# A change to a kernel

A Trainium2 kernel in raw Bass. Each change is traced through the code before it is run; then its result is given, and at the end why.

## The inputs

From the reference program:

~~~python
D_MODEL = 1024
BATCH = 1
SEQ = 256
DEPTH = 2
N_MEM = 256
N_MIXERS = 2
D_MIX = D_MODEL
XA_HEADS = 4
XA_HEAD_DIM = D_MODEL // 16
D_XA = XA_HEADS * XA_HEAD_DIM
D_TOK = D_MIX - D_XA
CONV_WIDTH = 3
ML_HEADS = 4
ML_HEAD_DIM = D_TOK // ML_HEADS
ML_CHUNK = 64
QK_CONV_WIDTH = 4
D_FF = 256 * int(math.ceil(8 * D_MODEL / 3 / 256))
LN_EPS = 1e-5
DEEPNORM_ALPHA = (2.0 * DEPTH) ** 0.25
DEEPNORM_BETA = (8.0 * DEPTH) ** -0.25
N_CONV_LAYERS = (DEPTH + 1) // 2
N_MLSTM_LAYERS = DEPTH // 2
D_IN_CONV = 3 * D_TOK + D_XA
D_IN_MLSTM = 4 * D_TOK + 2 * ML_HEADS + D_XA
DEPTH_2 = 1
CHUNK = 64
MAX_STREAM_CHUNKS = 64
POOL_WINDOWS = (2, 4, 8, 16)
POOL_GROUPS = len(POOL_WINDOWS)
D_POOL = D_MODEL // 2
POOL_GW = D_POOL // POOL_GROUPS
D_CONV = D_MODEL // 2
CONV_WIDTH_2 = 31
N_HEADS = 8
QK_NOPE = 64
QK_ROPE = 32
V_HEAD = 64
Q_LORA = 384
KV_LORA = 256
ROPE_THETA = 10000.0
Q_BLOCK = 128
N_BRANCH = 3
OFF_CONV = D_POOL
OFF_Q = OFF_CONV + 2 * D_CONV
N_EXPERTS = 16
def setup_inputs(seed=0):
    out = dict(first_inputs(seed))
    for name, value in second_inputs(seed + 1).items():
        if name != "x":
            out[name + "_2"] = value
    return out
def setup_inputs(seed=0):
    import zlib
    import numpy as np
    out = dict(_drawn_inputs(seed))
    spreads = {}
    factors = {'head_norm_g': 4.162,
     'b_gate_2': 2.727,
     'conv_b_2': 3.393,
     'conv_ln_g_2': 3.398,
     'conv_ln_b_2': 8.0,
     'q_norm_g_2': 8.0,
     'kv_norm_g_2': 4.369,
     'ln2_b_2': 2.796,
     'pool_scale_2': 5.841}
    for name, (base, spread) in spreads.items():
        noise = np.random.default_rng([zlib.crc32(name.encode()), seed]).standard_normal(out[name].shape)
        drawn = base * np.exp(spread * noise) if base else spread * noise
        out[name] = jnp.asarray(drawn.astype(out[name].dtype))
    for name, factor in factors.items():
        out[name] = (out[name] * factor).astype(out[name].dtype)
    return out
~~~

## The kernel

This version passes the check below. Parts that the changes do not touch are left out, as marked.

~~~python
import collections
import math
from contextlib import ExitStack
import numpy as np
import concourse.bass as bass
from concourse import mybir
from concourse.alu_op_type import AluOpType as ALU
D = 1024
T = 256
FF = 2816
NEXP = 16
NG = 4
# ... lines 13 to 17 left out
TILE = 2048
# ... lines 19 to 22 left out
    def ffn(gate, up, down, gi, ui, di, chunks, up0, late=None):
# ... lines 24 to 33 left out
    def rows(name, idx, blocks, n0, n1, step=2):
# ... lines 35 to 44 left out
    tiles.append(("w_in_conv", (0,), 0, 8, 2304, 2560))
    for j in range(3):
        for part in (1, 2, 0):
            n = 768 * part + 256 * j
            tiles.append(("w_in_conv", (0,), 0, 8, n, n + 256))
# ... lines 50 to 58 left out
        for part in range(2):
# ... lines 60 to 66 left out
        for part in range(2):
            n = 512 + 512 * part + 256 * j
            tiles.append(("w_in_2", (0,), 0, 8, n, n + 256))
# ... lines 70 to 76 left out
            tiles.append(("w_in_2", (0,), 0, 8, n, n + 256))
# ... lines 78 to 106 left out
RANKED = NEXP - FIXED
HALVES = [[(0, 64, q), (64, 128, q + 1)] for q in (0, 2, 5, 7, 9)]
PIECES = HALVES + [[(32 * i, 32 * i + 32, 4) for i in range(3)] + [(96, 128, 11)], [(32 * i, 32 * i + 32, 12 + i) for i in range(4)]]
# ... lines 110 to 116 stand in the diff
def job_columns(n):
    return sorted({q for _, _, q in PIECES[n]})
# ... lines 119 to 127 left out
    for p0, p1, q in PIECES[n]:
# ... lines 129 to 154 left out
class Signal:
    def __init__(self, sem, step=1):
        self.sem, self.step, self.value, self.after, self.dry = sem, step, 0, {}, True
    def up(self, *events):
        self.value += self.step
        for event in events:
            self.after[event] = self.value
        return self.sem, self.step
    def at(self, *event):
        return self.sem, self.after.get(event, self.step) if self.dry else self.after[event]
    def now(self):
        return self.sem, max(self.value, self.step)
    def mark(self, *event):
        self.after[event] = self.value
    def knows(self, *event):
        return event in self.after
# ... lines 171 to 174 left out
    def wait_ge(self, sem, value):
        if self.met.get(id(sem), 0) < value:
            self.e.wait_ge(sem, value)
            self.met[id(sem)] = value
# ... lines 179 to 212 left out
def blocks(ap, n):
    return ap.rearrange("p (b n) -> p b n", n=n)
# ... lines 215 to 223 left out
    def __init__(self, ar, at=0):
        self.ar, self.at = ar, at
    def take(self, n):
        self.at += n
        assert self.at <= AR, self.at
        return self.ar[:, self.at - n:self.at]
def program(nc, A, out):
# ... lines 231 to 234 left out
    with ctx:
        def sb(name, shape, dt=f32):
            return ctx.enter_context(nc.sbuf_tensor(name, shape, dt))
        def sem(name):
            return ctx.enter_context(nc.semaphore(name))
# ... lines 240 to 248 left out
        xe = nc.alloc_sbuf_tensor_at("xe", [128, 2, 8, T], f32, offset=xs_at)
        xhi, xlo = xs[:, 0, :, :], xs[:, 1, :, :]
# ... lines 251 to 258 stand in the diff
        kT = sb("kT", [128, 2, 2, T])
        vm = sb("vm", [128, 2, 2, T])
        rsum = sb("rsum", [128, 2, 2])
# ... lines 262 to 264 left out
        rstd = sb("rstd", [128, 2])
# ... lines 266 to 269 left out
        tsel = sb("tsel", [128, 2, T], f32r)
# ... lines 271 to 277 left out
        gbv = gb[:, :, :].rearrange("p a d -> p (a d)")
        pe, act, dve, pool = [Signal(sem(n)) for n in ("s_pe", "s_act", "s_dve", "s_pool")]
        whi_made, wlo_made = Signal(sem("s_whi")), Signal(sem("s_wlo"))
        pe2, act2, dve2 = [Signal(sem(n)) for n in ("o_pe", "o_act", "o_dve")]
        whi_made2, wlo_made2 = Signal(sem("o_whi")), Signal(sem("o_wlo"))
        main = Pass(pe, act, dve, whi_made, wlo_made)
# ... lines 284 to 297 stand in the diff
        for t in tiles:
            offs.append(offs[-1] + 128 * tile_width(t))
        main_tiles = len(tiles)
# ... lines 301 to 303 left out
        etiles = [expert_tiles(v == 0) for v in range(PASSES)]
# ... lines 305 to 309 left out
        def i_slot(v, i):
            g = eplace[v, i]
            return WSLOTS + ONCE.index(g) if g in ONCE else turn_of[g] % WSLOTS
        place = {}
# ... lines 314 to 327 left out
        class Memory:
            def __init__(self, arena, qT, pbuf):
                self.qT, self.pbuf = qT, pbuf.rearrange("p (h t n) -> p h t n", h=4, t=2)
                self.pT = [arena.take(2 * T).rearrange("p (m n) -> p m n", m=2) for _ in range(2)]
# ... lines 332 to 338 stand in the diff
        cwt = P("conv_w").rearrange("p (b w) -> p b w", w=3)
        arena = Arena(ar)
# ... lines 341 to 360 left out
        mem_of = (m0, m1)
        gin = ar[:, 0:2 * D]
        arena = Arena(ar)
# ... lines 364 to 367 left out
        hfl = hf[:, :, :, :].rearrange("p a b n -> p (a b n)")
# ... lines 369 to 375 left out
# ... lines 376 to 382 stand in the diff
# ... lines 383 to 397 left out
        sq = zc[:, :, 0:256]
# ... lines 399 to 403 left out
        wslots = [ar[:, 2 * D + TILE * i:2 * D + TILE * (i + 1)] for i in range(3)]
        wslots += [raw[(m4 + i) % NR][:, :] for i in range(2)] + held(m4) + [raw[(m4 + 2 + i) % NR][:, :] for i in range(2)]
        wslots += held(m4 + 1) + held(m4 + 2) + held(m4 + 3)
# ... lines 407 to 413 stand in the diff
# ... lines 414 to 430 left out
        key, rank = arena.take(RANKED), arena.take(RANKED)
# ... lines 432 to 452 left out
        y_hi, y_lo = [z[:, :, :, :].rearrange("p s b n -> p (s b n)") for z in (hhi, hlo)]
# ... lines 454 to 469 left out
        def tensor(e):
# ... lines 471 to 473 left out
            def mm(o, l, rr, start, stop):
                return e.matmul(o, l, rr, start=start, stop=stop)
            def tr(o, i, n):
                return e.transpose(o, i, ident[0:n, 0:n])
            class Tile:
                def __init__(self, name, n0=None, made=wlo_made):
                    self.i = i = st["tile"]
                    t = tiles[i]
                    assert t[0] == name and (n0 is None or t[4] == n0), (t, name, n0)
                    st["tile"] += 1
                    self.kb, self.k0, self.n, self.made, self.cuts = t[3] - t[2], t[2], t[5] - t[4], made, part_cuts(t)
                    self.hi, self.lo = tile_views(i)
                def wait(self, k):
                    need.wait_ge(*self.made.at(self.i, sum(k >= c for c in self.cuts[1:])))
                def used(self):
                    return ("tile", self.i)
            def claim(b, *key):
                if b in holder:
                    need.wait_ge(*emptied(holder[b]))
                holder[b] = key
                place[key] = bank_t[b]
                return bank_t[b]
            def bank(*key):
                st["bank"] += 1
                return claim((st["bank"] - 1) % 4, *key)
            def x_rows(n, t=None):
                def wait(k):
                    if n == 0:
                        need.wait_ge(*dve.at("xT", 0, k // 2))
                        return
                    for t_ in range(2) if t is None else [t]:
                        need.wait_ge(*dve.at("xT", n, k // 4, t_))
                return wait
# ... lines 507 to 515 left out
            def pair(key, w, hi, lo, wait, m=128):
                b = bank(*key)
                for j in range(w.n // m):
                    ins = cols(b[0:m, 256 * j:256 * j + 256], w, m * j, m, hi, lo, wait)
                ins.then_inc(*pe.up(("bank", key), w.used()))
            def parted(key, w, wait):
                for j in range(2):
                    b = bank(*key, j)
                    for k in range(w.kb):
                        w.wait(k)
                        wait(k)
                        wh, wl = w.hi[:, k, 128 * j:128 * j + 128], w.lo[:, k, 128 * j:128 * j + 128]
                        if k:
                            mm(b[:, 256:512], wl, xhi[:, k, :], False, False)
                        ins = mm(b[:, :], wh, xs[:, :, k, :], k == 0, k == w.kb - 1)
                        if k == 0:
                            mm(b[:, 256:512], wl, xhi[:, k, :], False, False)
                    ins.then_inc(*pe.up(("bank", (*key, j)), *([w.used()] if j else [])))
# ... lines 534 to 609 left out
                def down(w, t, c, done=()):
                    s = c % 2
                    rows_of(w, t, hhi[:, s, :, :], hlo[:, s, :, :], 0, outs(t), c == 0, c == CHUNKS - 1,
                            lambda k: need.wait_ge(*dve.at("hlo", f, c)), done)
# ... lines 614 to 649 left out
            def memory_values(l, amid):
                w, b = Tile("w_kv_mem", 256), bank("values", l)
                for t in range(2):
                    rows_of(w, t, mhi, mlo, 0, [(b[:, 256 * t:256 * t + 256], 0, 256)], True, True, mem_ready(l),
                            [[("bank", ("values", l)), w.used()]] if t else (), amid if t else ())
            def score(l, h):
# ... lines 656 to 662 stand in the diff
# ... lines 663 to 670 left out
            def values(l, pair):
# ... lines 672 to 678 left out
                ins.then_inc(*pe.up(("value", l, pair), *([("bank", ("mixedT", l))] if pair else [])))
# ... lines 680 to 692 stand in the diff
                ins = cols(b[0:36, 0:256], w, 0, 36, xhi, xlo, x_rows(4))
                ins.then_inc(*pe.up(("bank", ("gates",)), w.used()))
# ... lines 695 to 778 left out
            for j, w in enumerate(latents["w"]):
                rows_of(w, 0, xhi, xlo, w.k0, [(latents["y"][i][:, 0:c1 - c0], c0, c1) for i, (c0, c1) in enumerate(latent)], j == 0, False,
                        x_rows(6, 0), (), [(1, lambda: turn_x(6, 1, 0))] if j else ())
# ... lines 782 to 790 stand in the diff
                    for f, (i, k) in enumerate(blks):
# ... lines 792 to 977 left out
# ... lines 978 to 987 stand in the diff
# ... lines 988 to 1007 left out
                def up(n, j):
                    if j == 0:
                        claim(4 + 2 * (n % 2), "egate", v, n)
                        claim(5 + 2 * (n % 2), "eup", v, n)
                    out = [place["egate", v, n], place["eup", v, n]]
                    c0 = group_at(n)
                    ws = [(p0, p1, weights_in(n, q, j)) for p0, p1, q in PIECES[n]]
                    need.wait_ge(*s.act.at("gx", v, group_of(n), j))
                    for k in (2 * j, 2 * j + 1):
                        for z in range(2):
                            for p0, p1, w in ws:
                                ins = mm(out[z][p0:p1, :], gathered(group_of(n))[:, k, c0 + p0:c0 + p1], w[:, k % 2, 512 * z:512 * z + 512], k == 0, k == 7)
                    ins.then_inc(*s.pe.up(("used", v, n, j), *([("up", v, n)] if j == 3 else [])))
# ... lines 1021 to 1026 left out
                def columns(n):
                    b = bank("pbc", v, n)
                    need.wait_ge(*pool.at("sel16"))
                    need.wait_ge(*(s.dve.at("posvT", v) if v else dve.at("empty", ("placesT",))))
# ... lines 1031 to 1067 stand in the diff
                gather(0)
# ... lines 1069 to 1075 left out
                gather(1)
# ... lines 1077 to 1083 stand in the diff
                up(1, 1)
# ... lines 1085 to 1088 left out
                for n in range(2, JOBS + 1):
# ... lines 1090 to 1094 left out
                    if n % 2 == 0 and n + 1 < JOBS:
# ... lines 1096 to 1110 stand in the diff
            reg = e.alloc_register("flag_pe")
# ... lines 1112 to 1120 left out
        def scalar(e):
            need = Need(e)
            def took(key):
                return ("empty", key)
            def copy(o, i, **k):
                return e.activation(o, i, ACT.Copy, **k)
            def round_tile(i):
# ... lines 1128 to 1131 left out
                for n in range(len(part_cuts(t)) - 1):
# ... lines 1133 to 1137 left out
                    copy(whi[i % NS][:, c0:c1], raw_t[slot[i]][:, c0:c1]).then_inc(*made.up((i, n)))
            w = Stream(round_tile, main_tiles)
            def from_bank(key, o, i, *events, **k):
                need.wait_ge(*pe.at("bank", key))
# ... lines 1142 to 1147 stand in the diff
                    e.activation(hf[:, 0, t, :], place["open", f, t][:, 0:256], ACT.Silu).then_inc(*act.up(("opensilu", f, t)))
            def open_turn(f):
                need.wait_ge(*pe.at("bank", ("openT", f)))
                copy(hhi[:, 0, :, :], blocks(place["openT", f][:, :], 256)).then_inc(*act.up(("hhi", f, 0, 0)))
# ... lines 1152 to 1192 left out
            def load_gb(n, k):
                e.dma_start(gbv, A["ln"][k:k + 1, :].broadcast_to((128, 2 * D))).then_inc(*gb_in.up(("gb", n)))
# ... lines 1195 to 1209 left out
            def memory_values(l, between=lambda: None):
                w.tile(1)
                between()
# ... lines 1213 to 1219 stand in the diff
                for t in range(2):
# ... lines 1221 to 1230 left out
            def conv_mixer():
# ... lines 1232 to 1234 left out
                for j in range(3):
# ... lines 1236 to 1246 stand in the diff
# ... lines 1247 to 1377 left out
            for t in range(2):
                need.wait_ge(*pe.at("y", "latent", t, 1))
                for i, wdt in ((0, 384), (1, 256)):
                    if t or i:
                        need.wait_ge(*act.at("squares", t if i else 0, 0 if i else 1))
                    e.activation(junk[:, 0:wdt], place["y", "latent", 2 * t + i][:, 0:wdt], ACT.Square,
# ... lines 1384 to 1395 stand in the diff
                    for f, (i, k) in enumerate(blks):
# ... lines 1397 to 1520 left out
            e.activation(aff, blocks(place["router",][:, 0:32], 16), ACT.Sigmoid).then_inc(*act.up(("aff",), took(("router",))))
# ... lines 1522 to 1528 stand in the diff
# ... lines 1529 to 1539 left out
                def turn_h(n):
                    need.wait_ge(*s.pe.at("bank", ("hT", v, n)))
                    if n > 1:
                        need.wait_ge(*s.pe.at("bank", ("ey", v, n - 2, 1)))
                    copy(hTb[:, n % 2, :, :], blocks(place["hT", v, n][:, :], 128)).then_inc(*s.act.up(took(("hT", v, n)), ("hT", v, n)))
                def take(n, i):
# ... lines 1546 to 1551 stand in the diff
# ... lines 1552 to 1594 left out
        def vector(e):
            need = Need(e)
            def took(key):
                return ("empty", key)
# ... lines 1599 to 1611 left out
            def rest(lo, src, hi, event, scale=None):
# ... lines 1613 to 1615 left out
                return e.scalar_tensor_tensor(out=lo, in0=src, scalar=scale, in1=hi.bitcast(f32), op0=ALU.mult, op1=ALU.subtract)
# ... lines 1617 to 1622 stand in the diff
# ... lines 1623 to 1645 left out
                        then(e.tensor_tensor(corr[j], corr[j], place["up", f, c, j][:, 0:256], ALU.add), took(("up", f, c, j)))
# ... lines 1647 to 1673 left out
            def centre(n, t, gbt, loaded):
                need.wait_ge(*loaded)
                need.wait_ge(*dve.at("nmu", n, t))
                e.scalar_tensor_tensor(out=x[:, t, :], in0=r[:, t, :], scalar=nmu[:, t:t + 1], in1=gbt[:, 0:D], op0=ALU.add,
                                       op1=ALU.mult).then_inc(*dve.up(("centred", n, t)))
# ... lines 1679 to 1764 left out
            def finish(l):
                rest(mlo[:, 6:8, :], blocks(place["mixedT", l][:, :], 256), mhi[:, 6:8, :],
# ... lines 1767 to 1783 stand in the diff
                        blk = 2 * j + f
                        e.tensor_scalar(cacc[q][:, f, :], cz[q][:, f, 2:258], cwt[:, blk, 2:3], None,
                                        ALU.mult).then_inc(*dve.up(("cacc", j, f)))
                    for s in range(2):
                        for f in range(2):
                            blk = 2 * j + f
                            need.wait_ge(*dve.at("cacc", j, f))
# ... lines 1791 to 1800 stand in the diff
# ... lines 1801 to 1939 left out
            def conv_some(n):
                for _ in range(min(n, len(taps))):
# ... lines 1942 to 1949 left out
# ... lines 1950 to 1960 stand in the diff
                    hi, lo = (mhi[:, 4 + k, :], mlo[:, 4 + k, :]) if i == 0 else (hhi[:, 0, k, :], hlo[:, 0, k, :])
                    rest(lo, place["latentT", n][:, 256 * f:256 * f + 256], hi, ("lathi", i, k),
# ... lines 1963 to 1972 stand in the diff
# ... lines 1973 to 2049 left out
            e.tensor_tensor(ca, ca, place["rstd",][:, 0:256].unsqueeze(1).to_broadcast([128, 4, 256]),
                            ALU.mult).then_inc(*dve.up(("normed",), took(("rstd",))))
# ... lines 2052 to 2143 left out
                        e.tensor_scalar(flag[:, 1:2].bitcast(i32), flag[:, 0:1], 0.5, None, ALU.is_gt).then_inc(*dve.up(("flag",)))
# ... lines 2145 to 2151 stand in the diff
                    if v:
# ... lines 2153 to 2185 left out
                def take(n, i):
                    need.wait_ge(*s.act.at("yhi", v, n, i))
                    c0, c1 = 512 * i, 512 * i + 512
                    e.tensor_tensor(y_lo[:, c0:c1], place["ey", v, n, i][:, :], y_hi[:, c0:c1].bitcast(f32),
                                    ALU.subtract).then_inc(*s.dve.up(("ysplit", v, n, i), took(("ey", v, n, i))))
# ... lines 2191 to 2206 left out
                            ins = e.tensor_tensor(xa, xa, place["back", v, n, i, t][:, :], ALU.add)
                        else:
                            ins = e.scalar_tensor_tensor(out=xa, in0=xa, scalar=ALPHA2, in1=place["back", v, n, i, t][:, :], op0=ALU.mult, op1=ALU.add)
# ... lines 2210 to 2253 left out
                for n in part:
# ... lines 2255 to 2262 left out
# ... lines 2263 to 2268 stand in the diff
# ... lines 2269 to 2278 left out
# ... lines 2279 to 2293 stand in the diff
                for t in range(2):
                    centre(8, t, gbv, gb_in.at("gb", 7))
                    variance(8, t)
                for t in range(2):
                    scaled(8, t, gbv)
# ... lines 2299 to 2305 stand in the diff
                for t in range(2):
                    for n in range(2):
                        xa = half_of(x, t, n)
                        e.tensor_tensor(xa, xa, place["back", 0, JOBS - 1, n, t][:, :],
                                        ALU.add).then_inc(*dve2.up(("added", t), took(("back", 0, JOBS - 1, n, t))))
                for v in range(1, PASSES):
                    experts(v, over)
# ... lines 2313 to 2322 stand in the diff
            def then(ins, *events):
                ins.then_inc(*pool.up(*events))
                need.wait_ge(*pool.now())
            def rstd_of(n, t):
                need.wait_ge(*dve.at("ve", n, t))
                e.tensor_tensor(rstd[:, t:t + 1], ve[:, t:t + 1], mhalf[:, 0:1], ALU.pow).then_inc(*pool.up(("rstd", n, t)))
# ... lines 2329 to 2331 left out
# ... lines 2332 to 2338 stand in the diff
# ... lines 2339 to 2423 left out
        def sync(e):
            need = Need(e)
            def load(i, c0=0, c1=None, landed=None):
                w = tile_width(tiles[i])
                src = A["ws"][offs[i]:offs[i] + 128 * w].rearrange("(p c) -> p c", c=w)
                c1 = w if c1 is None else c1
                if prior[i] is not None:
# ... lines 2431 to 2449 stand in the diff
                elif wslot_after[turn_of[g]] is None:
                    need.wait_ge(*pe.at("bank", ("rstd",)))
# ... lines 2452 to 2463 left out
                else:
                    if j == 0:
                        need.wait_ge(*dve.at("rows"))
# ... lines 2467 to 2473 stand in the diff
                e.dma_start(xTr[:, 2 * n:2 * n + 2, :], blocks(A["xT"][:, :], T)[:, 2 * n:2 * n + 2, :]).then_inc(*xT_in[n].up(("xT",)))
# ... lines 2475 to 2479 left out
            for i in range(NR, main_tiles):
# ... lines 2481 to 2495 left out
                if i == out2_0:
                    need.wait_ge(*pe.at("bank", ("mean",)))
# ... lines 2498 to 2507 stand in the diff
# ... lines 2508 to 2520 left out
            for t in range(2):
                for h in range(2):
                    need.wait_ge(*dve.at("x", 8, t, h))
                    e.dma_start(half_of(ov, t, h), half_of(x, t, h)).then_inc(*out_in.up(("out", t, h)))
            need.wait_ge(*out_in.at("out", 1, 1))
        for engine in (tensor, scalar, vector, gpsimd, sync):
# ... lines 2527 to 2532 stand in the diff
                sync(e)
            @block.scalar
            def _(e):
# ... lines 2536 to 2553 left out
def lay_out(inputs):
# ... lines 2555 to 2561 left out
    for name, idx, k0, k1, n0, n1 in weight_tiles():
        w = a[name][idx] if idx else a[name]
# ... lines 2564 to 2571 stand in the diff
# ... lines 2572 to 2594 left out
    ln = np.stack([np.concatenate([p, q]) for p, q in zip(g, b)])
# ... lines 2596 to 2619 left out
~~~

## The check

Each version is built for the chip and then run in the instruction-level simulator with its race detector on. The run must end, and the outputs must be finite and agree with the reference within bounds. A version can fail by a data race, a semaphore race, a deadlock, NaN or inf, wrong values, a read of memory that it has not written, or a refusal by the build. The simulator fills memory that was never written with NaN and refuses most reads of bytes that still belong to an earlier tile.

## Change 1, to the kernel above

~~~diff
--- before.py
+++ after.py
@@ -110,7 +110,8 @@
 ROOM = 4 * [64] + [96] + 6 * [64] + 5 * [32]
 JOBS, PASSES = len(PIECES), 4
 WSLOTS = 15
-ONCE = (0, 8)
+LATE = (2 * 512, 3 * 512, 4 * 512)
+ONCE = (0, 8, 12, 17)
 EROWS = 768
 def halved(v, n, j):
     return (v, n, j) == (0, JOBS - 1, 5)
@@ -251,8 +252,10 @@
         mhi = sb("mhi", [128, 8, T], f32r)
         mlo = sb("mlo", [128, 8, T], f32r)
         hf = sb("hf", [128, 2, 2, T])
+        hs_at = -(-nc.sbuf_base // 32) * 32
         hhi = sb("hhi", [128, 2, 2, T], f32r)
         hlo = sb("hlo", [128, 2, 2, T], f32r)
+        hs = nc.alloc_sbuf_tensor_at("hs", [128, TILE], f32, offset=hs_at)
         gb = sb("gb", [128, 2, D])
         par = sb("par", [128, NPAR])
         brow = sb("brow", [128, 24])
@@ -284,14 +287,14 @@
         over = Pass(pe2, act2, dve2, whi_made2, wlo_made2)
         raw_in = [Signal(sem(f"s_raw{i}"), 16) for i in range(NR)]
         slot_in = [Signal(sem(f"s_slot{i}"), 16) for i in range(WSLOTS + len(ONCE))]
-        late_in = [Signal(sem(f"s_late{i}"), 16) for i in range(4)]
+        late_in = [[Signal(sem(f"s_late{k}{i}"), 16) for i in range(4)] for k in range(2)]
         par_in, brow_in, pos_in, x_in, mem_in, p_in, gb_in, gbin_in, hn_in, out_in = [
             Signal(sem(n), 16) for n in ("s_par", "s_brow", "s_pos", "s_x", "s_mem", "s_p", "s_gb", "s_gbin", "s_hn", "s_out")]
         xT_in = [Signal(sem(f"s_xT{q}"), 16) for q in range(4)]
         piece_in = [[Signal(sem(f"s_piece{i}{q}"), 16) for q in range(4)] for i in range(2)]
         means_in = Signal(sem("s_means"), 16)
         router_in = Signal(sem("s_router"), 16)
-        every = [pe, act, dve, pool, whi_made, wlo_made, pe2, act2, dve2, whi_made2, wlo_made2, *raw_in, *slot_in, *late_in, *xT_in, *piece_in[0], *piece_in[1],
+        every = [pe, act, dve, pool, whi_made, wlo_made, pe2, act2, dve2, whi_made2, wlo_made2, *raw_in, *slot_in, *late_in[0], *late_in[1], *xT_in, *piece_in[0], *piece_in[1],
                  par_in, brow_in, pos_in, x_in, mem_in, p_in, gb_in, gbin_in, hn_in, out_in, means_in, router_in]
         tiles = weight_tiles()
         offs = [0]
@@ -332,7 +335,7 @@
                 self.mx, self.sm, self.ri = arena.take(8), arena.take(8), arena.take(8)
         arena = Arena(ar)
         qT0 = arena.take(2 * T).rearrange("p (b n) -> p b n", b=2)
-        cb = arena.take(2 * T)
+        cb, c2, c0 = [blocks(arena.take(2 * T), 256) for _ in range(3)]
         cz = [arena.take(2 * 258).rearrange("p (b n) -> p b n", b=2) for _ in range(2)]
         cacc = [arena.take(2 * T).rearrange("p (b n) -> p b n", b=2) for _ in range(2)]
         m0 = Memory(arena, qT0, arena.take(8 * T))
@@ -376,7 +379,7 @@
         roped = wt2.rearrange("p (s t h n) -> p s t h n", s=4, t=2, h=8)
         zc = arena.take(4 * 286).rearrange("p (b n) -> p b n", b=4)
         ca = kT[:, :, :, :].rearrange("p a b n -> p (a b) n")
-        sg = hfl[:, 0:512]
+        sg, sg0 = hfl[:, 0:512], hfl[:, 512:1024]
         dwt = P("conv_dw").rearrange("p (b w) -> p b w", w=31)
         more = arena.take(2 * T)
         qf = arena.take(2 * 768).rearrange("p (t h n) -> p t h n", t=2, h=8)
@@ -407,7 +410,7 @@
         wslot_after = [None] * 3 + [("raw", m4), ("raw", m4 + 1)] + [("tile", m4)] * 2 + [("raw", m4 + 2), ("raw", m4 + 3)]
         wslot_after += [("tile", m4 + 1 + i) for i in range(3) for h in range(2)]
         assert len(wslots) == len(wslot_after) == WSLOTS
-        wslots += [xe[:, 0, :, :].rearrange("p b n -> p (b n)"), r[:, :, :].rearrange("p t d -> p (t d)")]
+        wslots += [xe[:, 0, :, :].rearrange("p b n -> p (b n)"), r[:, :, :].rearrange("p t d -> p (t d)"), hs[:, :], gbv]
         arena = Arena(ar, 2 * D + 3 * TILE)
         sel16 = vm[:, :, :, :].rearrange("p a b n -> p (a b n)")[0:16].rearrange("p (q n) -> p q n", n=64)
         hTb = kT[:, :, :, :].rearrange("p a b n -> p a (b n)").rearrange("p a (k n) -> p a k n", n=128)
@@ -656,7 +659,7 @@
                 b = bank("score", l, h)
                 s, blk = 64 * (h % 2), h // 2
                 qT = mem_of[l].qT
-                need.wait_ge(*act.at("query", l))
+                need.wait_ge(*(act.at("query", 1) if l else dve.at("summed", "q", 0, 1)))
                 need.wait_ge(*act.at("values", l))
                 for t in range(2):
                     ins = mm(b[:, 256 * t:256 * t + 256], qT[s:s + 64, blk, 128 * t:128 * t + 128], kT[s:s + 64, l, blk, :], True, True)
@@ -680,13 +683,13 @@
             def mix_ready(l):
                 return lambda j, k: need.wait_ge(*dve.at("mix", l, j))
             def conv_mixer():
-                pair(("q", 0), Tile("w_in_conv", 2304), xhi, xlo, x_rows(1))
+                parted(("q", 0), Tile("w_in_conv", 2304), x_rows(1))
                 steps = [lambda: (score(0, 0), score(0, 1)), lambda: (score(0, 2), score(0, 3)), lambda: turn(0, 0),
                          lambda: turn(0, 1), lambda: (values(0, 0), turn(0, 2)), lambda: turn(0, 3), lambda: values(0, 1),
                          lambda: None, lambda: None]
                 for j in range(3):
                     for i, part in enumerate((1, 2, 0)):
-                        pair(("conv", part, j), Tile("w_in_conv", 768 * part + 256 * j), xhi, xlo, x_rows(1))
+                        parted(("conv", part, j), Tile("w_in_conv", 768 * part + 256 * j), x_rows(1))
                         steps.pop(0)()
             def mlstm_mixer():
                 w, b = Tile("w_gates", 0), bank("gates")
@@ -782,9 +785,9 @@
             turn_x(6, 1, 1)
             big_rows("latent", "w_in_2", 4, xhi, xlo, lambda j, k: x_rows(6)(k), latent, opened=latents)
             def glu(j, between=lambda: None):
-                pair(("glu", 0, j), Tile("w_in_2", 512 + 256 * j), xhi, xlo, x_rows(6))
+                parted(("glu", 0, j), Tile("w_in_2", 512 + 256 * j), x_rows(6))
                 between()
-                pair(("glu", 1, j), Tile("w_in_2", 1024 + 256 * j), xhi, xlo, x_rows(6))
+                parted(("glu", 1, j), Tile("w_in_2", 1024 + 256 * j), x_rows(6))
             def latents_turned():
                 for n, blks in enumerate(LATENT_BANKS):
                     b = claim((4, 6, 5)[n], "latentT", n)
@@ -978,10 +981,10 @@
             def experts(v, s):
                 def job(n):
                     return JOBS * v + n
-                def weights_in(n, q, j):
+                def weights_in(n, q, j, width=D):
                     i = enumber[v][n, q, j]
                     need.wait_ge(*slot_in[i_slot(v, i)].at("we", v, i))
-                    return blocks(wslots[i_slot(v, i)], D)
+                    return blocks(wslots[i_slot(v, i)], width)
                 def gather(G):
                     need.wait_ge(*s.dve.at("pick", v, G))
                     for t in range(2):
@@ -1031,37 +1034,36 @@
                     for p0, p1, q in PIECES[n]:
                         ins = mm(b[p0:p1, 0:256], sel16[:, q, 0:p1 - p0], posvT if v else posT, True, True)
                     ins.then_inc(*s.pe.up(("bank", ("pbc", v, n))))
-                def down(n):
-                    y = [bank("ey", v, n, i) for i in range(2)]
+                def down(n, i):
+                    b, j = bank("ey", v, n, i), 4 + i
                     need.wait_ge(*s.act.at("hT", v, n))
-                    for j in (4, 5):
-                        ws = [(p0, p1, weights_in(n, q, j)) for p0, p1, q in PIECES[n]]
-                        if halved(v, n, j):
-                            for k in (2, 3):
-                                for c, q in enumerate(job_columns(n)) if k == 3 else ():
-                                    need.wait_ge(*late_in[c].at("late", q))
-                                for i in range(2):
-                                    for p0, p1, w in ws:
-                                        ins = mm(y[i][p0:p1, :], hTb[:, n % 2, k, p0:p1], w[:, k % 2, 512 * i:512 * i + 512], False, k == 3)
-                                    if k == 3:
-                                        ins.then_inc(*s.pe.up(("bank", ("ey", v, n, i)), *([("used", v, n, j)] if i else [])))
-                            continue
-                        for i in range(2):
-                            for k in (2 * j - 8, 2 * j - 7):
-                                for p0, p1, w in ws:
-                                    ins = mm(y[i][p0:p1, :], hTb[:, n % 2, k, p0:p1], w[:, k % 2, 512 * i:512 * i + 512], k == 0, k == 3)
-                            done = ([("bank", ("ey", v, n, i))] if j == 5 else []) + ([("used", v, n, j)] if i else [])
-                            if done:
-                                ins.then_inc(*s.pe.up(*done))
+                    ws = [(p0, p1, q, weights_in(n, q, j, 512)) for p0, p1, q in PIECES[n]]
+                    for k in range(4):
+                        if halved(v, n, j) and k > 1:
+                            for c, q in enumerate(job_columns(n)):
+                                need.wait_ge(*late_in[k - 2][c].at("late", k - 2, q))
+                        for p0, p1, q, w in ws:
+                            ins = mm(b[p0:p1, :], hTb[:, n % 2, k, p0:p1], w[:, k, :], k == 0, k == 3)
+                    ins.then_inc(*s.pe.up(("bank", ("ey", v, n, i)), ("used", v, n, j)))
                 def scatter(n, i):
                     need.wait_ge(*s.dve.at("T", v, n))
                     need.wait_ge(*s.dve.at("ysplit", v, n, i))
                     for t in range(2):
-                        key = ("back", v, n, i, t)
-                        b = claim(4 + 2 * t + i, *key) if n == JOBS - 1 else bank(*key)
+                        b = bank("back", v, n, i, t)
                         mm(b[:, :], tsel[:, n % 2, 128 * t:128 * t + 128], y_hi[:, 512 * i:512 * i + 512], True, False)
                         ins = mm(b[:, :], tsel[:, n % 2, 128 * t:128 * t + 128], y_lo[:, 512 * i:512 * i + 512], False, True)
-                        ins.then_inc(*s.pe.up(key))
+                        ins.then_inc(*s.pe.up(("back", v, n, i, t)))
+                def scatter_last(n, i):
+                    for t in range(2):
+                        claim(4 + 2 * t + i, "back", v, n, i, t)
+                    need.wait_ge(*s.dve.at("T", v, n))
+                    need.wait_ge(*s.act.at("yhi", v, n, i))
+                    for t in range(2):
+                        mm(place["back", v, n, i, t][:, :], tsel[:, n % 2, 128 * t:128 * t + 128], y_hi[:, 512 * i:512 * i + 512], True, False)
+                    need.wait_ge(*s.dve.at("ysplit", v, n, i))
+                    for t in range(2):
+                        ins = mm(place["back", v, n, i, t][:, :], tsel[:, n % 2, 128 * t:128 * t + 128], y_lo[:, 512 * i:512 * i + 512], False, True)
+                        ins.then_inc(*s.pe.up(("back", v, n, i, t)))
                 def gate(c):
                     for t in range(2 if v == 0 else 0):
                         gate_part(c, t)
@@ -1077,7 +1079,8 @@
                 turn_h(0)
                 weighted(1)
                 columns(0)
-                down(0)
+                for i in range(2):
+                    down(0, i)
                 if v == 0:
                     gate_part(0, 1)
                 up(1, 0)
@@ -1096,15 +1099,18 @@
                         gather(group_of(n + 1))
                         weighted(group_of(n + 1))
                     columns(n - 1)
-                    down(n - 1)
+                    for i in range(2):
+                        down(n - 1, i)
+                        if n == JOBS:
+                            scatter_last(n - 1, i)
+                    if n == JOBS:
+                        break
                     if n in GATE_AT:
                         gate(GATE_AT[n])
-                    if n < JOBS:
-                        up(n, 2)
+                    up(n, 2)
                     for i in range(2):
                         scatter(n - 1, i)
-                    if n < JOBS:
-                        up(n, 3)
+                    up(n, 3)
             experts(0, main)
             pe.mark("end")
             need.wait_ge(*dve.at("flag"))
@@ -1142,6 +1148,10 @@
                 copy(o, i(place[key]), **k).then_inc(*act.up(took(key), *events))
             def flat(b):
                 return b[:, :]
+            def second_halves(o, *key):
+                for j in range(2):
+                    need.wait_ge(*pe.at("bank", (*key, j)))
+                    copy(o[:, j, :], place[(*key, j)][:, 256:512]).then_inc(*act.up(("half", *key, j)))
             def open_silu(f):
                 for t in range(2):
                     need.wait_ge(*pe.at("bank", ("open", f, t)))
@@ -1213,7 +1223,10 @@
                 from_bank(("values", l), vm[:, l, :, :].rearrange("p b n -> p (b n)"), flat, ("values", l))
             def query(l):
                 w.tile()
-                from_bank(("q", l), mem_of[l].qT.rearrange("p b n -> p (b n)"), flat, ("query", l))
+                if l:
+                    from_bank(("q", l), mem_of[l].qT.rearrange("p b n -> p (b n)"), flat, ("query", l))
+                else:
+                    second_halves(mem_of[l].qT, "q", l)
             def score(l, h):
                 m = mem_of[l]
                 need.wait_ge(*dve.at("mx", l, h))
@@ -1236,11 +1249,13 @@
                     w.tile()
                     if j:
                         need.wait_ge(*dve.at("mix", 0, j))
-                    from_bank(("conv", 1, j), cb, flat, ("cb", j))
+                    second_halves(cb, "conv", 1, j)
                     steps.pop(0)()
                     w.tile()
+                    second_halves(c2, "conv", 2, j)
                     steps.pop(0)()
                     w.tile()
+                    second_halves(c0, "conv", 0, j)
                     steps.pop(0)()
                     need.wait_ge(*dve.at("gated", j))
                     copy(mhi[:, 2 * j:2 * j + 2, :], cacc[j % 2]).then_inc(*act.up(("mixhi", 0, 1 + j)))
@@ -1384,12 +1399,13 @@
                                  accum_out=ss[:, 2 * t + i:2 * t + i + 1]).then_inc(*act.up(("squares", t, i)))
             def glu(j, between=lambda: None):
                 w.tile()
+                need.wait_ge(*(dve.at("zc", 0) if j else act.at("squares", 1, 1)))
+                second_halves(blocks(sg0, 256), "glu", 0, j)
                 between()
                 w.tile()
-                need.wait_ge(*pe.at("bank", ("glu", 1, j)))
-                if j:
-                    need.wait_ge(*dve.at("zc", 0))
-                e.activation(sg, place["glu", 1, j][:, :], ACT.Sigmoid).then_inc(*act.up(("sg", j), took(("glu", 1, j))))
+                second_halves(blocks(sg, 256), "glu", 1, j)
+                need.wait_ge(*dve.at("summed", "glu", 1, j, 1))
+                e.activation(sg, sg, ACT.Sigmoid).then_inc(*act.up(("sg", j)))
             def latents_turned():
                 for n, blks in enumerate(LATENT_BANKS):
                     need.wait_ge(*pe.at("bank", ("latentT", n)))
@@ -1522,7 +1538,6 @@
             embedded(1, 0)
             embedded(1, 1)
             normed(7)
-            load_gb(7, 8)
             def experts(v, s):
                 def gather(G):
                     w_ = 128 * len(group_jobs(G))
@@ -1546,6 +1561,8 @@
                     need.wait_ge(*s.pe.at("bank", ("ey", v, n, i)))
                     if n:
                         need.wait_ge(*s.pe.at("back", v, n - 1, i, 1))
+                    if (v, n, i) == (0, 0, 0):
+                        need.wait_ge(*pe.at("used", 0, 0, 5))
                     copy(y_hi[:, 512 * i:512 * i + 512], place["ey", v, n, i][:, :]).then_inc(*s.act.up(("yhi", v, n, i)))
                 def gate(c):
                     if v == 0:
@@ -1617,6 +1634,11 @@
             def then(ins, *events):
                 ins.then_inc(*dve.up(*events))
                 need.wait_ge(*dve.now())
+            def summed(o, *key):
+                for j in range(2):
+                    need.wait_ge(*act.at("half", *key, j))
+                    e.tensor_tensor(o[:, j, :], o[:, j, :], place[(*key, j)][:, 0:256], ALU.add).then_inc(
+                        *dve.up(("summed", *key, j), took((*key, j))))
             def open_gate(f):
                 for t in range(2):
                     need.wait_ge(*act.at("opensilu", f, t))
@@ -1767,17 +1789,18 @@
                      ("mixhi", l, 0)).then_inc(*dve.up(("mix", l, 0), took(("mixedT", l))))
             def conv_mixer():
                 w.tile()
+                summed(mem_of[0].qT, "q", 0)
                 steps = [lambda: (score(0, 0), score(0, 1)), lambda: (score(0, 2), score(0, 3), divide(0, 0, 1)), lambda: divide(0, 2, 3),
                          lambda: None, lambda: None, lambda: None, lambda: None, lambda: finish(0), lambda: None]
                 for j in range(3):
                     q = j % 2
                     w.tile()
+                    summed(cb, "conv", 1, j)
                     steps.pop(0)()
                     w.tile()
-                    need.wait_ge(*act.at("cb", j))
-                    need.wait_ge(*pe.at("bank", ("conv", 2, j)))
-                    then(e.tensor_tensor(cz[q][:, :, 2:258], blocks(cb, 256), blocks(place["conv", 2, j][:, :], 256), ALU.mult),
-                         took(("conv", 2, j)))
+                    summed(c2, "conv", 2, j)
+                    need.wait_ge(*dve.at("summed", "conv", 2, j, 1))
+                    then(e.tensor_tensor(cz[q][:, :, 2:258], cb, c2, ALU.mult))
                     steps.pop(0)()
                     need.wait_ge(*pool.at("cz", q))
                     for f in range(2):
@@ -1791,10 +1814,9 @@
                             e.scalar_tensor_tensor(out=cacc[q][:, f, :], in0=cz[q][:, f, s:s + 256], scalar=cwt[:, blk, s:s + 1],
                                                    in1=cacc[q][:, f, :], op0=ALU.mult, op1=ALU.add).then_inc(*dve.up(("cacc", j, f)))
                     w.tile()
-                    need.wait_ge(*dve.at("cacc", j, 1))
-                    need.wait_ge(*pe.at("bank", ("conv", 0, j)))
-                    e.tensor_tensor(cacc[q], cacc[q], blocks(place["conv", 0, j][:, :], 256),
-                                    ALU.mult).then_inc(*dve.up(("gated", j), took(("conv", 0, j))))
+                    summed(c0, "conv", 0, j)
+                    need.wait_ge(*dve.at("summed", "conv", 0, j, 1))
+                    e.tensor_tensor(cacc[q], cacc[q], c0, ALU.mult).then_inc(*dve.up(("gated", j)))
                     steps.pop(0)()
                     rest(mlo[:, 2 * j:2 * j + 2, :], cacc[q], mhi[:, 2 * j:2 * j + 2, :],
                          ("mixhi", 0, 1 + j)).then_inc(*dve.up(("mix", 0, 1 + j)))
@@ -1950,11 +1972,11 @@
                     ins.then_inc(*dve.up(("tap", b, tap)))
             def glu(j):
                 need.wait_ge(*act.at("sg", j))
-                need.wait_ge(*pe.at("bank", ("glu", 0, j)))
+                need.wait_ge(*dve.at("summed", "glu", 0, j, 1))
                 need.wait_ge(*pool.at("zc"))
-                e.tensor_tensor(zc[:, 2 * j:2 * j + 2, 30:286], blocks(sg, 256), blocks(place["glu", 0, j][:, :], 256),
-                                ALU.mult).then_inc(*dve.up(("zc", j), took(("glu", 0, j))))
+                e.tensor_tensor(zc[:, 2 * j:2 * j + 2, 30:286], blocks(sg, 256), blocks(sg0, 256), ALU.mult).then_inc(*dve.up(("zc", j)))
             w.tile()
+            summed(blocks(sg0, 256), "glu", 0, 0)
             for n, blks in enumerate(LATENT_BANKS):
                 need.wait_ge(*act.at("lathi", *blks[-1]))
                 for f, (i, k) in enumerate(blks):
@@ -1963,10 +1985,13 @@
                          P(("q_g", "kv_g")[i], k, k + 1)).then_inc(*dve.up(("latT", i, k), *(
                              [took(("latentT", n))] if f == len(blks) - 1 else [])))
             w.tile()
+            summed(blocks(sg, 256), "glu", 1, 0)
             glu(0)
             w.tile()
+            summed(blocks(sg0, 256), "glu", 0, 1)
             conv_some(5)
             w.tile()
+            summed(blocks(sg, 256), "glu", 1, 1)
             conv_some(5)
             glu(1)
             conv_some(4)
@@ -2145,7 +2170,7 @@
             def spread():
                 need.wait_ge(*pe.at("bank", ("placesT",)))
                 e.tensor_copy(posT, place["placesT",][0:16, 0:256]).then_inc(*dve.up(took(("placesT",))))
-            def experts(v, s, part=range(JOBS + 1)):
+            def experts(v, s, part=range(JOBS + 1), amid=None):
                 at = posv if v else posq
                 def pick(G):
                     need.wait_ge(*pool.at("slot"))
@@ -2263,6 +2288,8 @@
                     columns(n - 1)
                     for i in range(2):
                         take(n - 1, i)
+                        if i == 0 and n == JOBS and amid:
+                            amid()
                     if n in GATE_AT:
                         gate(GATE_AT[n])
                     for i in range(2):
@@ -2279,15 +2306,16 @@
             def load_flag():
                 need.wait_ge(*dve.at("flag"))
                 e.reg_load(reg, flag[0:1, 1:2].bitcast(i32))
-            def last_add(t, h):
+            def last_add(t, h, s=dve):
                 y = place["back", 0, JOBS - 1, h, t]
                 need.wait_ge(*pe.at("back", 0, JOBS - 1, h, t))
                 need.wait_ge(*dve.at("added", t))
                 e.scalar_tensor_tensor(out=half_of(r, t, h), in0=half_of(x, t, h), scalar=1.0, in1=y[:, :], op0=ALU.mult, op1=ALU.add,
-                                       accum_out=rsum[:, t, h:h + 1]).then_inc(*dve.up(("r", 8, t, h)))
+                                       accum_out=rsum[:, t, h:h + 1]).then_inc(*s.up(("r", 8, t, h)))
+            def first_halves(s=dve):
+                for t in range(2):
+                    last_add(t, 0, s)
             def last_norm():
-                for t in range(2):
-                    last_add(t, 0)
                 for t in range(2):
                     last_add(t, 1)
                     mean(8, t)
@@ -2299,7 +2327,7 @@
             experts(0, main, range(JOBS))
             met, value = dict(need.met), dve.value
             with e.If_ne(reg, 0):
-                experts(0, main, (JOBS,))
+                experts(0, main, (JOBS,), first_halves)
                 dve.mark("end")
                 for s in (pe, act, dve, pool, *raw_in, *slot_in):
                     need.wait_ge(*s.at("end"))
@@ -2313,10 +2341,12 @@
                 dve2.mark("end")
                 for s in (pe2, act2, dve2):
                     need.wait_ge(*s.at("end"))
+                first_halves(dve2)
+                need.wait_ge(*dve2.now())
                 last_norm()
             need.met, dve.value = met, value
             with e.Else():
-                experts(0, main, (JOBS,))
+                experts(0, main, (JOBS,), first_halves)
                 last_norm()
         def gpsimd(e):
             need = Need(e)
@@ -2332,7 +2362,7 @@
             then(e.memset(mhalf[:, :], -0.5))
             for t in range(2):
                 rstd_of(1, t)
-            need.wait_ge(*act.at("query", 0))
+            need.wait_ge(*act.at("half", "q", 0, 1))
             for q in range(2):
                 e.memset(cz[q][:, :, 0:2], 0.0).then_inc(*pool.up(("cz", q)))
             for t in range(2):
@@ -2431,19 +2461,24 @@
                     need.wait_ge(*wlo_made.at(prior[i], len(part_cuts(tiles[prior[i]])) - 2))
                 e.dma_start(raw_t[slot[i]][:, c0:c1], src[:, c0:c1]).then_inc(*(landed or raw_in[slot[i]]).up(("raw", i)))
             rows_of = {}
-            def load_expert(v, i, late=False):
+            def load_expert(v, i, late=None):
                 n, q, j = etiles[v][i]
                 at, g = i_slot(v, i), eplace[v, i]
-                if late:
-                    e.dma_start(wslots[at][:, D:2 * D], A["we"][bass.ds(rows_of[q] + 128 * j, 128), D:2 * D] if q in rows_of else
-                                A["we"][0:128, D:2 * D]).then_inc(*late_in[job_columns(n).index(q)].up(("late", q)))
+                if late is not None:
+                    c0, c1 = LATE[late:late + 2]
+                    e.dma_start(wslots[at][:, c0:c1], A["we"][bass.ds(rows_of[q] + 128 * j, 128), c0:c1] if q in rows_of else
+                                A["we"][0:128, c0:c1]).then_inc(*late_in[late][job_columns(n).index(q)].up(("late", late, q)))
                     return
-                if g in ONCE:
-                    if ONCE.index(g):
-                        need.wait_ge(*dve.at("centred", 7, 1))
-                        need.wait_ge(*act.at("sq", 7, 1))
-                    else:
-                        need.wait_ge(*pe.at("bank", ("rstd",)))
+                if g == ONCE[0]:
+                    need.wait_ge(*pe.at("bank", ("rstd",)))
+                elif g == ONCE[1]:
+                    need.wait_ge(*dve.at("centred", 7, 1))
+                    need.wait_ge(*act.at("sq", 7, 1))
+                elif g == ONCE[2]:
+                    need.wait_ge(*pe.at("tile", main_tiles - 1))
+                elif g == ONCE[3]:
+                    for t in range(2):
+                        need.wait_ge(*dve.at("x", 7, t, 1))
                 elif turn_of[g] >= WSLOTS:
                     v_, i_ = esequence[ring[turn_of[g] - WSLOTS]]
                     need.wait_ge(*(over if v_ else main).pe.at("used", v_, *[etiles[v_][i_][m] for m in (0, 2)]))
@@ -2467,7 +2502,7 @@
                         rows_of[q] = e.value_load(first_row[0:1, q:q + 1], min_val=0, max_val=EROWS * 15)
                     src = A["we"][bass.ds(rows_of[q] + 128 * j, 128), :]
                 if halved(v, n, j):
-                    e.dma_start(wslots[at][:, 0:D], src[:, 0:D]).then_inc(*slot_in[at].up(("we", v, i)))
+                    e.dma_start(wslots[at][:, 0:LATE[0]], src[:, 0:LATE[0]]).then_inc(*slot_in[at].up(("we", v, i)))
                 else:
                     e.dma_start(wslots[at], src).then_inc(*slot_in[at].up(("we", v, i)))
             for n in range(4):
@@ -2498,10 +2533,14 @@
                     e.dma_start(wr, blocks(A["wr"][:, :], NEXP)).then_inc(*router_in.up(("router",)))
                     for n in range(4):
                         load_expert(0, n)
-            for i in (*range(4, 8), *range(9, 15), 8, *range(15, len(etiles[0]))):
+            for i in (*range(4, 8), 9, 10, 11, 13, 14, 8, 15, 17, 16, 18, 12, *range(19, len(etiles[0]))):
                 load_expert(0, i)
-            for i in range(len(etiles[0]) - len(job_columns(JOBS - 1)), len(etiles[0])):
-                load_expert(0, i, late=True)
+            for late in range(2):
+                for i in range(len(etiles[0]) - len(job_columns(JOBS - 1)), len(etiles[0])):
+                    load_expert(0, i, late)
+            n, _, j = etiles[0][ONCE[3]]
+            need.wait_ge(*pe.at("used", 0, n, j))
+            e.dma_start(gbv, A["ln"][8:9, :].broadcast_to((128, 2 * D))).then_inc(*gb_in.up(("gb", 7)))
             for s in (*raw_in, *slot_in):
                 s.mark("end")
             need.wait_ge(*dve.at("flag"))
@@ -2527,6 +2566,7 @@
             engine(Counting())
         for s in every:
             s.value, s.dry = 0, False
+        print(gb_in.after)
         with nc.Block() as block:
             @block.sync
             def _(e):
@@ -2564,8 +2604,8 @@
         w = w[128 * k0:128 * k1, n0:n1].reshape(k1 - k0, 128, n1 - n0).transpose(1, 0, 2)
         parts.append(w.reshape(-1))
     ws = np.concatenate(parts)
-    up = a["exp_w_up_2"][0].reshape(NEXP, 4, 2, 128, D).transpose(0, 1, 3, 2, 4)
-    down = a["exp_w_down_2"][0].reshape(NEXP, 2, 2, 128, D).transpose(0, 1, 3, 2, 4)
+    up = a["exp_w_up_2"][0].reshape(NEXP, 4, 2, 128, D).transpose(0, 1, 3, 2, 4).reshape(NEXP, 4, 128, 2 * D)
+    down = a["exp_w_down_2"][0].reshape(NEXP, 4, 128, 2, 512).transpose(0, 3, 2, 1, 4).reshape(NEXP, 2, 128, 2 * D)
     we = np.concatenate([up, down], axis=1).reshape(NEXP * EROWS, 2 * D)
     par = np.zeros((128, NPAR), np.float32)
     def put(name, v):
~~~

### Trace

1. The hunks, in order.
- Constants: `LATE = (1024, 1536, 2048)`; `ONCE` grows to (0, 8, 12, 17).
- SBUF: `hs` [128, 2048] f32 laid over `hhi`/`hlo`.
- Semaphores: `late_in` becomes 2 x 4, and all eight are in `every`.
- Arena: `cb` joined by `c2`, `c0`. `sg0` is `hfl[:, 512:1024]`.
- `wslots` gains `hs` and `gbv`.
- Tensor: `q` 0, conv and glu use `parted`, two banks each. `down(n, i)` is per output half, and `scatter_last` is new.
- Scalar: `second_halves`; glu sigmoid from SBUF; `load_gb(7, 8)` removed; `yhi` 0,0,0 gains a wait.
- Vector: `summed`, `amid`, `first_halves` on `dve` or `dve2`.
- Pool: the `cz` memset waits on the new `half` event.
- Sync: load conditions, load order, late pieces in two steps, and the load of `gbv` for `("gb", 7)`. `print(gb_in.after)`.
- `lay_out`: `down` is reordered.

2. `hs`: `hhi` is 2*2*256*4 = 4096 bytes per partition, `hlo` the same, so together 8192 = 2048*4. `hs_at` is the base rounded to 32, taken just before `hhi`. The overlay covers both exactly, if the allocator aligns the same way. The sizes agree.

3. `parted` against `summed`. For j = 0 the bank holds columns 0:256 = wh*xhi, and 256:512 = wh*xlo + wl*xhi. At k = 0 the whole-bank matmul with start=True comes first, then the wl matmul with start False, which adds to bits just set. `second_halves` copies 256:512 to `o[:, j, :]` and posts `half`. `summed` waits for `half` and adds 0:256 from the same bank, so one PSUM input and one SBUF input. Its `took` is the second and last reader's, so freeing the bank there covers both readers. The sum is wh*xhi + wh*xlo + wl*xhi.

4. Do the consumers wait for both j? The waits on `("summed", ..., 1)` use one increasing counter on the vector queue. That queue is strict FIFO, so the j = 1 increment implies the j = 0 one. `cz` waits for conv 2's j = 1, which also follows conv 1's sums. `score` waits for `summed q 0 1`. The sigmoid waits for `summed glu 1 j 1`. All closed by those lines.

5. Can the next j overwrite `cb`, `c2` or `c0` early? Scalar waits `mix 0 j` before conv 1 of trip j. That event is the `rest` of the previous trip, after `gated`, which read `c0`, and after `cz`, which read `cb` and `c2`. Ordered. For `sg0` at glu 1, the wait is `zc 0`, which read both `sg` and `sg0`. Ordered as well.

6. Down layout. `reshape(NEXP, 4, 128, 2, 512).transpose(0, 3, 2, 1, 4)` gives [expert, half, p, k, 512]. `weights_in(..., 512)` views 2048 columns as k = 0..3 of 512. `down(n, i)` uses tile j = 4 + i and `w[:, k, :]`. This matches `hTb[:, n%2, k]`. The late pieces are 1024:1536 for k = 2 and 1536:2048 for k = 3, and `late_in[k - 2]` waits for each. The first piece covers k = 0, 1 by `0:LATE[0]`. Consistent.

7. `hs` as a once slot is loaded after the last main tile is read, while `y_hi`/`y_lo` live in the same bytes. The first `y_hi` write waits `pe.at("used", 0, 0, 5)`. Which tile has g = 12 depends on `expert_tiles`, which is left out. Whether it is job 0's cannot be settled from these lines.

8. `first_halves`. On the Else path, `amid` runs between take 0 and take 1 on vector. `last_add(t, 0)` waits for `back` of h = 0, which `scatter_last(n-1, 0)` produces once `ysplit` of half 0 is posted by the preceding take. Vector does not wait for half 1 before that, so there is no cycle. The overflow path recomputes with `dve2` and waits `dve2.now()`. Closed.

9. `gb_in` now. Scalar's `load_gb(n, k)` does `gb_in.up(("gb", n))`, and sync now does `gb_in.up(("gb", 7))` too. How does `Signal` number them? `up` adds 16 to `self.value` in emission order and stores `after[event]`. The dry pass runs `(tensor, scalar, vector, gpsimd, sync)`: scalar's loads take 16, 32, ... and sync's `("gb", 7)` takes the last value. Then `s.value, s.dry = 0, False`, and the real emission begins with `@block.sync`, followed by `@block.scalar`.

10. Real pass, by hand. Sync emits first: `gb_in.value` 0 -> 16, `after[("gb", 7)] = 16`. Scalar follows: its first `load_gb` gets 32, the second 48, and so on, each 16 above the dry value. Vector's block comes in the part left out, but `sync` and `scalar` stand before it. So vector reads `at("gb", first)` = 32 and `at("gb", 7)` = 16.

11. What happens at run time? Sync's load is issued only after `pe.at("used", 0, n, j)` for an expert tile, at the end of the main program. Until then the semaphore holds 16 per scalar load done. After the first scalar load it is 16, but vector's first `gb` wait asks for 32. `gbv` is a single buffer [128, 2D], so the second scalar load must follow the use of the first contents by vector's `centre`/`scaled`. The lines with that wait (1195 to 1209 and others) are left out, but the single buffer requires one. Vector stands at 32, scalar's next load waits for vector, and sync's extra 16 waits for PE, which needs the normalised x from vector. That is a cycle.

12. If the missing wait allowed one extra load in flight, the last wait before experts would still be short by 16, since only scalar's loads have run then, and sync's depends on the experts. So some earlier `gb` wait still blocks. The `("gb", 7)` wait at 16 would be met far too early, a wrong-order fault, but it lies behind the block. `print(gb_in.after)` shows the dry numbers, which do not reveal the shift.

13. Could other signals share this pattern? `late_in`, `slot_in` and `raw_in` are raised in sync in the printed lines. `first_halves(dve2)` and `dve` are raised in vector only. So `gb_in` is the one changed to two issuing engines.

14. Weighing: the arithmetic, banks and layout of `parted`, `summed` and `down` hold in the printed lines. The slot of g = 12 rests on unseen code. The `gb_in` numbering shifts each of scalar's loads by 16 in the real emission, so the early vector wait needs an increment that comes only after the experts. A hang near the first layer norm is forecast. A semaphore race report on the same signal is the runner-up.

Verdict before the run: it deadlocks (chance of passing: 7 in 100).

### Result

The version deadlocked.

~~~text
DeadlockException: Deadlock detected!
simulate(): machine quiescent with 53 timeline(s) still parked — deadlock:
  core 0 I-10349: parked on SemWait { wait: SyncWait { sync_type: semaphore, id: 102, ant_name: Some("s_dve"), wait_mode: sem_ge_imm, wait_value: Some(112), wait_reg: None }, receive_overhead_ns: 29 }
  core 0 I-10368:
~~~

## Trying a fix

Steps 9 to 11 found this: sync's early emission takes the first 16 of `gb_in`, so vector asks 16 too many. The parked wait for `s_dve` 112 is likely downstream of vector's block. The cut message names neither its engine nor the other waits. A separate `Signal` restores both counts.

~~~diff
--- before.py
+++ after.py
@@ -294,7 +294,8 @@
         piece_in = [[Signal(sem(f"s_piece{i}{q}"), 16) for q in range(4)] for i in range(2)]
         means_in = Signal(sem("s_means"), 16)
+        gb_last = Signal(sem("s_gblast"), 16)
         router_in = Signal(sem("s_router"), 16)
         every = [pe, act, dve, pool, whi_made, wlo_made, pe2, act2, dve2, whi_made2, wlo_made2, *raw_in, *slot_in, *late_in[0], *late_in[1], *xT_in, *piece_in[0], *piece_in[1],
-                 par_in, brow_in, pos_in, x_in, mem_in, p_in, gb_in, gbin_in, hn_in, out_in, means_in, router_in]
+                 par_in, brow_in, pos_in, x_in, mem_in, p_in, gb_in, gbin_in, hn_in, out_in, means_in, router_in, gb_last]
         tiles = weight_tiles()
         offs = [0]
@@ -2321,5 +2322,5 @@
                     mean(8, t)
                 for t in range(2):
-                    centre(8, t, gbv, gb_in.at("gb", 7))
+                    centre(8, t, gbv, gb_last.at("gb", 7))
                     variance(8, t)
                 for t in range(2):
@@ -2541,5 +2542,5 @@
             n, _, j = etiles[0][ONCE[3]]
             need.wait_ge(*pe.at("used", 0, n, j))
-            e.dma_start(gbv, A["ln"][8:9, :].broadcast_to((128, 2 * D))).then_inc(*gb_in.up(("gb", 7)))
+            e.dma_start(gbv, A["ln"][8:9, :].broadcast_to((128, 2 * D))).then_inc(*gb_last.up(("gb", 7)))
             for s in (*raw_in, *slot_in):
                 s.mark("end")
@@ -2567,5 +2568,4 @@
         for s in every:
             s.value, s.dry = 0, False
-        print(gb_in.after)
         with nc.Block() as block:
             @block.sync
~~~

With `gb_last`, scalar's loads again count from 16 and `centre(8, ...)` waits for sync's own 16. The signal is in `every`, so its dry value is reset. One more semaphore is needed, which should fit. The main risk is a second fault hidden so far: tile 12 in `hs`, whose bytes `y_hi` reuses after the wait on `("used", 0, 0, 5)`, rests on left-out code. Chance of passing: 77 in 100.

The patched version passed the check.

The run confirms that the new counter ends the deadlock in the simulator; the patched version was not run on a chip. The patch cures the fault and gives up nothing of the change except the debug `print`, a hunk that no run tested alone. It costs one semaphore. Placing the parked `s_dve` wait behind vector's block stays a guess at left-out lines. The forecast's doubt about tile 12 did not show in this run.

## Why change 1 failed

The rule comes from the code: `Signal.up` numbers events in the order in which the engines are emitted. In the real emission `at` hands out the new number of an event that is already emitted again, and the counting pass's number of any other. A wait on a counter raised by two engines is sound when the increments that it counts include its own event's and can all arrive before it, and each increment that it does not count is ordered after the wait or after the counted ones. Here vector's early waits counted sync's increment, which cannot arrive before them. Before change 1 `("gb", 7)` was raised by scalar's own `load_gb`, after its earlier loads, so the two orders agreed. The wrong values are compiled into the instructions, so a chip would hang too.

The trace in hindsight. The forecast was right, and by the cause that the repair removes. Steps 9 to 11 decided it. Step 14 goes too far in saying that the missing increment comes only after the experts: sync issues that load behind all its expert loads and the late pieces, with no wait for the use of the last tiles, so the load can be issued while the last expert work still runs. It still comes too late for the early norms.

Steps 11 and 12 infer scalar's wait between loads of `gbv` from the single buffer, because those lines are left out. The message does not show which norm stopped, so the place "near the first layer norm" stays open. Step 7 left the owner of once slot 12 open. The patched version keeps those lines and passes, which settles that doubt for the simulator only. The wait for `("gb", 7)` at 16, called a fault in step 12, is gone in effect: the patched version still waits for 16, but on `gb_last`, which only sync's load raises.

To carry over. When an increment moves to another engine but keeps its counting semaphore, check whether values are assigned in emission order, and recount each wait with the number that stands when the wait is emitted: the real emission's if the event is already emitted again, otherwise the counting pass's. Then check that the increments counted can all arrive before that wait.
